# A change to a kernel

A Trainium2 kernel in Tile for eight cores. Each change is traced through the code before it is run; then its result is given, and at the end why.

## The inputs

From the reference program:

~~~python
D_MODEL = 1024
BATCH = 1
SEQ = 1024
DEPTH = 1
ATTN_WIDTH = D_MODEL // 2
SSM_WIDTH = D_MODEL - ATTN_WIDTH
HEAD_DIM = 64
N_Q_HEADS = ATTN_WIDTH // HEAD_DIM
N_KV_HEADS = 2
Q_PER_KV = N_Q_HEADS // N_KV_HEADS
KV_WIDTH = N_KV_HEADS * HEAD_DIM
WINDOW = 128
BLOCK = 128
SSM_GROUP = 16
N_SSM_GROUPS = SSM_WIDTH // SSM_GROUP
STATE = 64
D_FF = 4 * D_MODEL
IN_WIDTH = ATTN_WIDTH + 2 * KV_WIDTH + SSM_WIDTH
N_MOD = 6
EPS = 1e-6
NEG_INF = -1e30
DT_MIN = 1e-3
DT_MAX = 1e-1
kernel_name = "hymba_swa_s5_sqrelu_adaln"
_drawn_inputs = setup_float32
def setup_float32(seed: int = 0) -> dict:
    key = jax.random.key(0)
    ks = jax.random.split(key, 32)
    f32 = jnp.float32
    def nrm(k, shape, scale):
        return jax.random.normal(k, shape, f32) * scale
    def gain(k, shape):
        return 1.0 + 0.05 * jax.random.normal(k, shape, f32)
    L, G, P, C = DEPTH, N_SSM_GROUPS, STATE, SSM_GROUP
    n_idx = jnp.arange(P, dtype=f32)[None, None, :]
    return {
        "x": nrm(ks[0], (BATCH, SEQ, D_MODEL), 1.0),
        "c": nrm(ks[1], (BATCH, D_MODEL), 1.0),
        "w_ada": nrm(ks[2], (L, D_MODEL, N_MOD * D_MODEL), 0.5 * D_MODEL ** -0.5),
        "b_ada": nrm(ks[3], (L, N_MOD * D_MODEL), 0.02),
        "pre_mix_g": gain(ks[4], (L, D_MODEL)),
        "w_in": nrm(ks[5], (L, D_MODEL, IN_WIDTH), D_MODEL ** -0.5),
        "attn_sinks": nrm(ks[6], (L, N_Q_HEADS), 0.5),
        "lam_re": -0.5 * jnp.exp(0.05 * jax.random.normal(ks[7], (L, G, P), f32)),
        "lam_im": math.pi * n_idx + 0.01 * jax.random.normal(ks[8], (L, G, P), f32),
        "log_dt": jax.random.uniform(ks[9], (L, G), f32, math.log(DT_MIN), math.log(DT_MAX)),
        "b_re": nrm(ks[10], (L, G, P, C), (2.0 * C) ** -0.5),
        "b_im": nrm(ks[11], (L, G, P, C), (2.0 * C) ** -0.5),
        "c_re": nrm(ks[12], (L, G, C, P), (2.0 * P) ** -0.5 * 4.0),
        "c_im": nrm(ks[13], (L, G, C, P), (2.0 * P) ** -0.5 * 4.0),
        "d_skip": nrm(ks[14], (L, SSM_WIDTH), 1.0),
        "w_glu": nrm(ks[15], (L, SSM_WIDTH, SSM_WIDTH), SSM_WIDTH ** -0.5),
        "b_glu": nrm(ks[16], (L, SSM_WIDTH), 0.02),
        "attn_out_g": gain(ks[17], (L, ATTN_WIDTH)),
        "ssm_out_g": gain(ks[18], (L, SSM_WIDTH)),
        "w_out": nrm(ks[19], (L, D_MODEL, D_MODEL), D_MODEL ** -0.5),
        "post_mix_g": gain(ks[20], (L, D_MODEL)),
        "pre_mlp_g": gain(ks[21], (L, D_MODEL)),
        "w_mlp_in": nrm(ks[22], (L, D_MODEL, D_FF), D_MODEL ** -0.5),
        "w_mlp_out": nrm(ks[23], (L, D_FF, D_MODEL), D_FF ** -0.5),
        "post_mlp_g": gain(ks[24], (L, D_MODEL)),
    }
def setup_float32(seed=0):
    import zlib
    import numpy as np
    out = dict(_drawn_inputs(seed))
    spreads = {}
    factors = {'pre_mix_g': 3.466,
     'attn_sinks': 3.321,
     'lam_re': 8.0,
     'b_glu': 8.0,
     'attn_out_g': 5.806,
     'ssm_out_g': 5.423,
     'post_mix_g': 3.548,
     'pre_mlp_g': 3.499,
     'post_mlp_g': 4.282}
    for name, (base, spread) in spreads.items():
        noise = np.random.default_rng([zlib.crc32(name.encode()), seed]).standard_normal(out[name].shape)
        drawn = base * np.exp(spread * noise) if base else spread * noise
        out[name] = __import__('jax').numpy.asarray(drawn.astype(out[name].dtype))
    for name, factor in factors.items():
        out[name] = (out[name] * factor).astype(out[name].dtype)
    return out
def setup_inputs():
    return {k: jnp.asarray(v).astype(jnp.bfloat16) for k, v in setup_float32(0).items()}
~~~

## The kernel

This version passes the check below. Parts that the changes do not touch are left out, as marked.

~~~python
import math
import numpy as np
import concourse.bass as bass
from concourse import mybir
from concourse.libnrt import (
    PhysicalAddress,
    get_dma_mask_from_physical,
    logical_to_physical_core_id,
)
BF = mybir.dt.bfloat16
F32 = mybir.dt.float32
OP = mybir.AluOpType
AF = mybir.ActivationFunctionType
ET = mybir.EngineType
AX = mybir.AxisListType
EPS = 1e-6
GROUPS = [list(range(8))]
MAGIC = 12582912.0
WARM = (3, 6, 0, 0, 0, 3, 0, 0, 0, 3)
TWO_PI = 6.2831850
def input_shard_spec():
    all8 = ("core_a", "core_b", "hbm")
    return {
        "c": (None, all8),
        "w_ada": (None, all8, None),
        "lam_re": (None, all8, None),
        "lam_im": (None, all8, None),
        "log_dt": (None, all8),
        "b_re": (None, all8, None, None),
        "b_im": (None, all8, None, None),
        "c_re": (None, all8, None, None),
        "c_im": (None, all8, None, None),
        "d_skip": (None, all8),
        "w_mlp_in": (None, None, "hbm"),
        "w_mlp_out": (None, "hbm", None),
    }
def phys_of(logical, node_id):
    return logical_to_physical_core_id(logical, node_id, trn_type="TRN2")
def nbits(mask):
    return bin(mask).count("1")
def kernel(tc, ins, outs):
    from contextlib import ExitStack
    nc = tc.nc
    out = outs[0]
    V, S, G, PE, SY = nc.vector, nc.scalar, nc.gpsimd, nc.tensor, nc.sync
    pm_np = np.zeros((8, 1), dtype=np.float32)
    pm_np[0, 0] = 1e33
    pm_dram = nc.inline_tensor(pm_np, name="pm_tab")
    with ExitStack() as es:
        es.enter_context(nc.allow_non_contiguous_dma(reason="small parameter vectors"))
        es.enter_context(nc.allow_low_precision(reason="bf16 operands"))
        sb = es.enter_context(tc.sbuf_pool(name="sb", bufs=1))
        ps = es.enter_context(tc.psum_pool(name="ps", bufs=1))
        def st(shape, dt, name, tag=None):
            if tag:
                return sb.tile(shape, dt, name=name, tag=tag)
            return sb.tile(shape, dt, name=name)
        def one(dt=F32, n=512):
            return ps.tile([128, n], dt, name="p1", tag="p1", bufs=7)
        modp = st([128, 48], F32, "modp")
        moda = st([128, 8, 48], F32, "moda")
        u_sb = st([128, 512], BF, "u_sb")
        ux = st([128, 8, 64], BF, "ux")
        kvo = st([128, 256], BF, "kvo")
# ... lines 65 to 86 left out
        def load(o, i, after=None):
            d = SY.dma_start(out=o, in_=i)
            if len(bulk) >= 4:
                tc.add_manual_dep(d.ins, bulk[-4].ins.name, sync_dep, reason="few loads in flight")
            if after is not None:
                tc.add_manual_dep(d.ins, after.ins.name, sync_dep, reason="exchange first")
            bulk.append(d)
        xo = st([128, 1024], BF, "xo")
        c_col = st([128, 1], BF, "c_col")
        SY.dma_start(out=c_col[:], in_=ins["c"][0, :].unsqueeze(1))
        wa0 = st([128, 2048], BF, "wa0", "wa0")
        load(wa0[:, 0:1024], ins["w_ada"][0, :, 0:1024])
# ... lines 99 to 103 left out
        S.dma_start(out=lamr[0:4, 0:64], in_=ins["lam_re"][0, :, :])
        S.dma_start(out=lamr[4:8, 0:64], in_=ins["lam_im"][0, :, :])
        ldt = st([128, 4], BF, "ldt")
        S.dma_start(out=ldt[:], in_=ins["log_dt"][0, :].partition_broadcast(128))
        vrow = st([56, 128], BF, "vrow")
        S.dma_start(out=vrow[0:48, :], in_=ins["b_ada"][0].rearrange("(r c) -> r c", c=128))
        S.dma_start(out=vrow[48:56, :], in_=ins["pre_mix_g"][0].rearrange("(r c) -> r c", c=128))
# ... lines 111 to 116 left out
        G.affine_select(out=ident[:], in_=ident[:], pattern=[[-1, 128]], compare_op=OP.is_equal, fill=0.0, base=0, channel_multiplier=1)
        jj = st([128, 18], F32, "jj")
        G.iota(jj[:, 0:9], pattern=[[1, 9]], base=0, channel_multiplier=0, allow_small_or_imprecise_dtypes=True)
        G.iota(jj[:, 9:18], pattern=[[-1, 9]], base=8, channel_multiplier=0, allow_small_or_imprecise_dtypes=True)
        kk = st([128, 128], F32, "kk")
        G.iota(kk[:], pattern=[[1, 128]], base=0, channel_multiplier=0, allow_small_or_imprecise_dtypes=True)
        bst = st([128, 2, 4, 16], BF, "bst")
        G.dma_start(out=bst[0:64, 0], in_=ins["b_re"][0].rearrange("g p c -> p g c"))
        G.dma_start(out=bst[64:128, 0], in_=ins["b_im"][0].rearrange("g p c -> p g c"))
        crows = st([64, 2, 128], BF, "crows")
        G.dma_start(out=crows[:, 0, 0:64], in_=ins["c_re"][0].rearrange("g c p -> (g c) p"))
        G.dma_start(out=crows[:, 0, 64:128], in_=ins["c_im"][0].rearrange("g c p -> (g c) p"))
        dsk = st([16, 4], BF, "dsk")
        G.dma_start(out=dsk[:], in_=ins["d_skip"][0].rearrange("(g c) -> c g", c=16))
        base = st([128, 256], F32, "base")
        G.iota(base[:], pattern=[[-1, 256]], base=128, channel_multiplier=1, allow_small_or_imprecise_dtypes=True)
        G.affine_select(out=base[:], in_=base[:], pattern=[[-1, 256]], compare_op=OP.is_ge, fill=1e33, base=128, channel_multiplier=1)
        G.affine_select(out=base[:], in_=base[:], pattern=[[1, 256]], compare_op=OP.is_ge, fill=1e33, base=-1, channel_multiplier=-1)
        eps = st([128, 1], F32, "eps")
        V.memset(eps[:], EPS)
        mhalf = st([128, 1], F32, "mhalf")
        V.memset(mhalf[:], -0.5)
        onef = st([128, 1], F32, "onef")
        V.memset(onef[:], 1.0)
# ... lines 141 to 160 left out
        V.tensor_copy(out=idsw[:, 0:64], in_=ident[:, 64:128])
        V.tensor_copy(out=idsw[:, 64:128], in_=ident[:, 0:64])
        rep = st([16, 128], BF, "rep")
        V.tensor_copy(out=rep[:].rearrange("p (s c) -> p s c", s=8), in_=ident[0:16, 0:16].unsqueeze(1).to_broadcast([16, 8, 16]))
        def rstd_pool(mean):
            t = sb.tile([128, 1], F32, name="rs_t", tag="rs_t", bufs=4)
            G.tensor_scalar(out=t[:], in0=mean, scalar1=1.0, scalar2=EPS, op0=OP.mult, op1=OP.add)
            r = sb.tile([128, 1], F32, name="rs_r", tag="rs_r", bufs=8)
            G.tensor_tensor(out=r[:], in0=t[:], in1=mhalf[:], op=OP.pow)
            return r
        def rstd_act(r, mean, bias=None):
            S.activation(out=r[:], in_=mean, func=AF.Abs_reciprocal_sqrt, scale=1.0, bias=eps[:] if bias is None else bias)
            return r
        wps = ps.tile([128, 512], F32, name="warm", tag="warm", bufs=1)
        def warm(n, cols=512):
            for _ in range(n):
                PE.matmul(out=wps[:, 0:cols], lhsT=ones[:], rhs=wsrc[:, 0:cols], start=True, stop=True)
        def junk(eng="a"):
            return sb.tile([128, 1024], BF, name="jk" + eng, tag="jk" + eng, bufs=1)
        def small(n, name):
            return st([128, n], F32, name)
        def diag(r, scale=None, eng=V):
            d = sb.tile([128, 128], BF, name="dgr", tag="dgr", bufs=2)
            if scale is None:
                eng.tensor_scalar(out=d[:], in0=ident[:], scalar1=r[:], scalar2=None, op0=OP.mult)
            else:
                eng.tensor_scalar(out=d[:], in0=ident[:], scalar1=r[:], scalar2=scale, op0=OP.mult, op1=OP.mult)
            return d
        cth = small(1, "cth")
        S.activation(out=cth[:], in_=c_col[:], func=AF.Exp, scale=-1.0)
        V.tensor_copy(out=lamr[:, 64:128], in_=lamr[:, 0:64])
        V.tensor_scalar(out=cth[:], in0=cth[:], scalar1=1.0, scalar2=None, op0=OP.add)
        V.reciprocal(out=cth[:], in_=cth[:])
        c_act = st([128, 1], BF, "c_act")
        V.tensor_tensor(out=c_act[:], in0=cth[:], in1=c_col[:], op=OP.mult)
        dt = small(4, "dt")
        S.activation(out=dt[:], in_=ldt[:], func=AF.Exp)
        warm(WARM[0])
        pv = one(BF, 1024)
        PE.transpose(out=pv[:, 64:72], in_=lamr[:], identity=ident[0:8, 0:8])
        pmod = one()
        for j in range(16):
            if j == 8:
                pvr = one(BF, 1024)
                PE.transpose(out=pvr[:, 0:56], in_=vrow[:], identity=ident[0:56, 0:56])
            PE.matmul(out=pmod[:, j:j + 1], lhsT=wa0[:, 128 * j:128 * j + 128], rhs=c_act[:], start=True, stop=True)
        warm(WARM[1])
        lam = small(8, "lam")
        V.tensor_copy(out=lam[:], in_=pv[:, 64:72])
# ... lines 210 to 213 left out
        V.tensor_tensor(out=dd[:], in0=lam2, in1=lam2, op=OP.mult)
        V.tensor_tensor(out=dd[:, 0], in0=dd[:, 0], in1=dd[:, 1], op=OP.add)
        lrd = small(4, "lrd")
        fq = small(4, "fq")
        V.tensor_tensor(out=lrd[:], in0=lr, in1=dt[:], op=OP.mult)
        V.scalar_tensor_tensor(out=fq[:], in0=li, scalar=1.0 / (2.0 * math.pi), in1=dt[:], op0=OP.mult, op1=OP.mult)
        V.reciprocal(out=dd[:, 0], in_=dd[:, 0])
        mg = st([128, 4, 18], F32, "mg")
        V.tensor_tensor(out=mg[:], in0=lrd[:].unsqueeze(2).to_broadcast([128, 4, 18]), in1=jj[:].unsqueeze(1).to_broadcast([128, 4, 18]), op=OP.mult)
        def frac(eng, t, tmp):
            eng.tensor_scalar(out=tmp, in0=t, scalar1=MAGIC, scalar2=MAGIC, op0=OP.add, op1=OP.subtract)
            eng.tensor_tensor(out=t, in0=t, in1=tmp, op=OP.subtract)
        V.tensor_tensor(out=il[:], in0=lam2, in1=dd[:, 0].unsqueeze(1).to_broadcast([128, 2, 4]), op=OP.mult)
        tmp4 = small(4, "tmp4")
        vc = small(88, "vc")
        frac(V, fq[:], tmp4[:])
        V.tensor_scalar(out=vc[:, 0:48], in0=pvr[:, 0:48], scalar1=0.125, scalar2=None, op0=OP.mult)
        S.activation(out=mg[:], in_=mg[:], func=AF.Exp)
        an = st([128, 2, 4, 18], F32, "an")
        ant = st([128, 2, 4, 18], F32, "ant")
        f8 = small(4, "f8")
        V.tensor_tensor(out=an[:, 0], in0=fq[:].unsqueeze(2).to_broadcast([128, 4, 18]), in1=jj[:].unsqueeze(1).to_broadcast([128, 4, 18]), op=OP.mult)
        V.tensor_scalar(out=f8[:], in0=fq[:], scalar1=8.0, scalar2=None, op0=OP.mult)
        V.tensor_scalar(out=an[:, 1], in0=an[:, 0], scalar1=0.25, scalar2=None, op0=OP.add)
        modp_ready = V.tensor_tensor(out=modp[:, 0:16], in0=pmod[:, 0:16], in1=vc[:, 0:16], op=OP.add)
        inc = cc.remote_dma_broadcast_einops(moda[:, :, 0:16], modp[:, 0:16], remote_sem=s_mod0, repeat="R p f -> S p R f")
        cc.wait_inc(s_mod0, inc, acquire=[moda[:, :, 0:16]])
# ... lines 241 to 243 left out
        mx2 = small(2, "mx2")
        S.activation(out=junk()[:, 0:512], in_=xo[:, 0:512], func=AF.Square, scale=1.0 / 32.0, accum_out=mx2[:, 0:1])
        V.scalar_tensor_tensor(out=junk("v")[:, 0:512], in0=xo[:, 512:1024], scalar=1.0 / 1024.0, in1=xo[:, 512:1024], op0=OP.mult, op1=OP.mult, accum_out=mx2[:, 1:2])
        mxe = small(1, "mxe")
        S.activation(out=mxe[:], in_=mx2[:, 0:1], func=AF.Identity, bias=eps[:])
        ro = small(1, "ro")
        S.activation(out=ro[:], in_=mx2[:, 1:2], func=AF.Ln, bias=mxe[:])
        S.activation(out=ro[:], in_=ro[:], func=AF.Exp, scale=-0.5)
        V.tensor_scalar(out=ant[:], in0=an[:], scalar1=MAGIC, scalar2=MAGIC, op0=OP.add, op1=OP.subtract)
        V.tensor_copy(out=crows[:, 1, 0:64], in_=crows[:, 0, 64:128])
        V.tensor_copy(out=crows[:, 1, 64:128], in_=crows[:, 0, 0:64])
        V.tensor_tensor(out=an[:], in0=an[:], in1=ant[:], op=OP.subtract)
        cs = [st([128, 4, 128], F32, "cs%d" % i) for i in range(2)]
        cst = st([128, 2, 4, 128], F32, "cst", "ta")
        G.tensor_tensor(out=cs[0][:], in0=f8[:].unsqueeze(2).to_broadcast([128, 4, 128]), in1=kk[:].unsqueeze(1).to_broadcast([128, 4, 128]), op=OP.mult)
        V.tensor_copy(out=vc[:, 48:56], in_=pvr[:, 48:56])
        S.preload_act_table_set("trig_and_small")
        do = diag(ro)
        S.activation(out=an[:], in_=an[:], func=AF.Sin, scale=TWO_PI)
        for q in (1, 3):
# ... lines 264 to 279 left out
        xTo = [one(), one(F32, 128), one(F32, 384)]
        def part(k):
            return (0, k) if k < 4 else (1, 0) if k == 4 else (2, k - 5)
        for k in range(8):
# ... lines 284 to 286 left out
        PE.matmul(out=pmisc[:, 0:64], lhsT=idsw[:], rhs=bst[:, 0].rearrange("p g c -> p (g c)"), start=True, stop=True)
        PE.matmul(out=pmisc[:, 128:192], lhsT=crows[:, 0, :], rhs=ident[0:64, 0:64], start=True, stop=True)
        PE.matmul(out=pmisc[:, 192:256], lhsT=crows[:, 1, :], rhs=ident[0:64, 0:64], start=True, stop=True)
        warm(WARM[2])
        mod = small(48, "mod")
        V.tensor_reduce(out=mod[:, 0:16], in_=moda[:, :, 0:16].rearrange("p r f -> p f r"), axis=AX.X, op=OP.add)
        a1 = small(8, "a1")
        V.scalar_tensor_tensor(out=a1[:], in0=mod[:, 8:16], scalar=1.0, in1=vc[:, 48:56], op0=OP.add, op1=OP.mult)
        V.tensor_scalar(out=cst[:, 0], in0=cs[0][:], scalar1=MAGIC, scalar2=MAGIC, op0=OP.add, op1=OP.subtract)
        G.tensor_tensor(out=cs[0][:], in0=cs[0][:], in1=cst[:, 0], op=OP.subtract)
        hTa = st([128, 5, 128], BF, "hTa")
        hTb = st([128, 3, 128], BF, "hTb")
        def hTo(k):
            return hTa[:, k] if k < 5 else hTb[:, k - 5]
        def mod_dve(dst, src, k, a, b):
            V.tensor_scalar(out=dst, in0=src, scalar1=a[:, k:k + 1], scalar2=b, op0=OP.mult, op1=OP.add)
        def mod_act(dst, src, k, a, b):
            S.activation(out=dst, in_=src, func=AF.Identity, scale=a[:, k:k + 1], bias=b)
        for k in range(8):
            i, o = part(k)
            (mod_dve if k < 5 else mod_act)(hTo(k), xTo[i][:, 128 * o:128 * o + 128], k, a1, mod[:, k:k + 1])
        V.tensor_scalar(out=bst[:, 1].rearrange("p g c -> p (g c)"), in0=pmisc[:, 0:64], scalar1=dn, scalar2=None, op0=OP.mult)
        ca = st([128, 4, 16], F32, "ca")
        cb = st([128, 4, 16], F32, "cb")
        S.activation(out=ca[:].rearrange("p g c -> p (g c)"), in_=pmisc[:, 128:192], func=AF.Copy, scale=up)
        S.activation(out=cb[:].rearrange("p g c -> p (g c)"), in_=pmisc[:, 192:256], func=AF.Copy, scale=-1.0)
        KO = (0, 4, 1, 5, 2, 6, 3, 7)
        pu = [one(F32, 256), one(F32, 256)]
        for i, k in enumerate((0, 5, 1, 6, 2, 7, 3, 4)):
            for hf in range(2):
                PE.matmul(out=pu[hf][:], lhsT=hTo(k), rhs=w_in[:, k, 768 + 256 * hf:1024 + 256 * hf], start=(i == 0), stop=(i == 7))
        PE.matmul(out=pmisc[:, 64:68], lhsT=rep[:], rhs=dsk[:], start=True, stop=True)
        pw = st([128, 2, 4, 18], F32, "pw")
        V.tensor_tensor(out=pw[:], in0=an[:], in1=mg[:].unsqueeze(1).to_broadcast([128, 2, 4, 18]), op=OP.mult)
        pI, pR = pw[:, 0], pw[:, 1]
        qd = st([128, 2, 4, 8], F32, "qd")
        V.tensor_tensor(out=qd[:], in0=pw[:, :, :, 9:17], in1=pw[:, :, :, 10:18], op=OP.subtract)
        qx = st([128, 2, 2, 4, 8], F32, "qx")
        for i in range(2):
            V.tensor_tensor(out=qx[:, i], in0=qd[:], in1=il[:, i].unsqueeze(1).unsqueeze(3).to_broadcast([128, 2, 4, 8]), op=OP.mult)
        qq = st([128, 2, 4, 8], F32, "qq")
        V.tensor_tensor(out=qq[:, 1], in0=qx[:, 0, 1], in1=qx[:, 1, 0], op=OP.add)
        V.tensor_tensor(out=qq[:, 0], in0=qx[:, 0, 0], in1=qx[:, 1, 1], op=OP.subtract)
        uv = u_sb[:].rearrange("p (r c g) -> p r g c", r=8, g=4)
        S.copy(out=uv[:, 4:8], in_=pu[1][:].rearrange("p (r g c) -> p r g c", r=4, g=4))
        u_ready = S.copy(out=uv[:, 0:4], in_=pu[0][:].rearrange("p (r g c) -> p r g c", r=4, g=4))
        S.activation(out=cst[:, 1], in_=cs[0][:], func=AF.Sin, scale=0.5 * TWO_PI)
        S.activation(out=cs[0][:], in_=cs[0][:], func=AF.Sin, scale=sgt)
        nt = st([128, 2, 4, 9, 16], F32, "nt", "nt")
        B9 = [128, 4, 9, 16]
        def cg(t):
            return t[:].unsqueeze(2).to_broadcast(B9)
        def pg(i):
            return pw[:, i, :, 0:9].unsqueeze(3).to_broadcast(B9)
        G.tensor_tensor(out=nt[:, 0], in0=cg(ca), in1=pg(1), op=OP.mult)
        inc = cc.remote_dma_broadcast_einops(
# ... lines 343 to 345 left out
        G.tensor_tensor(out=nt[:, 1], in0=cg(cb), in1=pg(0), op=OP.mult)
        G.tensor_tensor(out=nd[:, :, 7:16, :], in0=nt[:, 0], in1=nt[:, 1], op=OP.add)
        for q in range(2, 4):
            load(w_in[:, 2 * q:2 * q + 2, 0:512], wiv[:, 2 * q:2 * q + 2, 0:512], after=u_ready if q == 2 else None)
        wa1 = st([128, 4096], BF, "wa1", "te")
        for q in range(4):
            load(wa1[:, 1024 * q:1024 * q + 1024], ins["w_ada"][0, :, 2048 + 1024 * q:3072 + 1024 * q])
        wout = st([128, 8, 1024], BF, "wout")
        wov = ins["w_out"][0].rearrange("(k p) n -> p k n", p=128)
        wgl = st([128, 4, 512], BF, "wgl")
# ... lines 356 to 358 left out
        for q in (4, 5):
            load(wout[:, q], wov[:, q])
        B4 = [128, 4, 8, 16]
        wt2 = st([128, 2, 4, 8, 16], F32, "wt2", "td2")
        def bsj(k):
            return bst[:, k].unsqueeze(2).to_broadcast(B4)
        def pwj(i):
            return qq[:, i].unsqueeze(3).to_broadcast(B4)
        wb = st([128, 4, 128], BF, "wb")
        V.tensor_tensor(out=wt2[:, 0], in0=bsj(0), in1=pwj(1), op=OP.mult)
        V.tensor_tensor(out=wt2[:, 1], in0=bsj(1), in1=pwj(0), op=OP.mult)
        V.tensor_tensor(out=wb[:].rearrange("p g (s c) -> p g s c", s=8), in0=wt2[:, 0], in1=wt2[:, 1], op=OP.add)
        dgd = st([128, 4, 128], BF, "dgd")
        dskf = small(4, "dskf")
        S.copy(out=dskf[:], in_=pmisc[:, 64:68])
        pkv = one()
        for k in range(8):
            PE.matmul(out=pkv[:, 0:128], lhsT=w_in[:, k, 512:640], rhs=hTo(k), start=(k == 0), stop=(k == 7))
        for k in range(8):
            PE.matmul(out=pkv[:, 128:256], lhsT=hTo(k), rhs=w_in[:, k, 640:768], start=(k == 0), stop=(k == 7))
        S.copy(out=kvo[:], in_=pkv[:, 0:256])
# ... lines 380 to 388 left out
        qT = st([128, 4, 128], BF, "qT")
        pq = one()
        def query(ks):
            for k in ks:
                for h in range(4):
                    PE.matmul(out=pq[:, 128 * h:128 * h + 128], lhsT=w_in[:, k, 128 * h:128 * h + 128], rhs=hTo(k), start=(k == 0 and h == 0), stop=(k == 7 and h == 3))
        query((0, 1))
        query((2, 3))
        warm(WARM[3])
        pux = one(BF, 512)
        uxf = ux[:].rearrange("p s c -> p (s c)")
        for g in range(4):
            PE.transpose(out=pux[:, 128 * g:128 * g + 128], in_=uxf[:, bass.ds(g, 128, step=4)], identity=ident[:])
        ug = st([128, 4, 128], BF, "ug")
        S.copy(out=ug[:].rearrange("p g k -> p (g k)"), in_=pux[:])
        S.activation(out=cst[:, 0], in_=cst[:, 1], func=AF.Square)
        S.activation(out=cs[1][:], in_=cst[:, 0], func=AF.Identity, scale=-2.0, bias=onef[:])
        m12 = st([128, 2, 4, 128], BF, "m12", "m12")
        pwt = one(BF, 512)
        for g in range(4):
            PE.transpose(out=pwt[:, 128 * g:128 * g + 128], in_=wb[:, g], identity=ident[:])
        V.tensor_copy(out=m12[:, 1].rearrange("p g (h n) -> p g h n", h=2)[:, :, 0], in_=pwt[:].rearrange("p (g h n) -> p g h n", g=4, h=2)[:, :, 1])
        V.tensor_copy(out=m12[:, 1].rearrange("p g (h n) -> p g h n", h=2)[:, :, 1], in_=pwt[:].rearrange("p (g h n) -> p g h n", g=4, h=2)[:, :, 0])
        V.tensor_copy(out=m12[:, 0].rearrange("p g n -> p (g n)"), in_=pwt[:])
        V.tensor_copy(out=bb[:, :, 7, :], in_=wb[:, :, 112:128])
        for g in range(4):
            S.activation(out=dgd[:, g], in_=ident[:], func=AF.Copy, scale=dskf[:, g:g + 1])
        pS = [one(), one()]
        gi = st([128, 2, 512], F32, "gi", "nt")
        for i in (1, 0):
            for g in range(4):
                PE.matmul(out=pS[i][:, 128 * g:128 * g + 128], lhsT=m12[:, i, g], rhs=ug[:, g], start=True, stop=True)
        for i in (1, 0):
            V.tensor_tensor(out=gi[:, i], in0=pS[i][:], in1=cs[1 - i][:].rearrange("p g k -> p (g k)"), op=OP.mult)
        V.tensor_tensor(out=gi[:, 0], in0=gi[:, 0], in1=gi[:, 1], op=OP.add)
        dec = st([128, 4, 128], F32, "dec", "ti")
        G.tensor_copy(out=dec[:], in_=mg[:, :, 8:9].to_broadcast([128, 4, 128]))
        G.memset(dec[:, :, 0:1], 0.0)
        gs = st([128, 4, 128], F32, "gs", "tj")
        V.tensor_tensor_scan(out=gs[:].rearrange("p g k -> p (g k)"), data0=dec[:].rearrange("p g k -> p (g k)"), data1=gi[:, 0], initial=0.0, op0=OP.mult, op1=OP.add)
        V.tensor_tensor(out=p12[0][:, :, 1:128], in0=gs[:, :, 0:127], in1=cs[1][:, :, 0:127], op=OP.mult)
        V.tensor_tensor(out=p12[1][:, :, 1:128], in0=gs[:, :, 0:127], in1=cs[0][:, :, 0:127], op=OP.mult)
        bias = st([128, 8, 256], BF, "bias", "tc")
        G.tensor_scalar(out=base[:, 0:128], in0=base[:, 0:128], scalar1=1.0, scalar2=pm[:], op0=OP.mult, op1=OP.add)
        for h in range(8):
            G.tensor_scalar(out=bias[:, h // 4 * 4 + h % 2 * 2 + h // 2 % 2, :], in0=base[:], scalar1=-8.0 * 2.0 ** (-(h + 1)), scalar2=0.0, op0=OP.mult, op1=OP.add)
        n2 = st([128, 4, 128], BF, "n2")
        pn2 = one()
        PE.matmul(out=pn2[:].rearrange("p (g n) -> p g n", g=4), lhsT=idsw[:], rhs=nd[:, :, 8:16, :].rearrange("p g b c -> p g (b c)"), start=True, stop=True)
        query(range(4, 8))
        kS = st([128, 256], BF, "kS")
        pks = one(F32, 256)
        PE.matmul(out=pks[:, 128:256], lhsT=idsw[:], rhs=kvo[:, 0:128], start=True, stop=True)
        PE.matmul(out=pks[:, 0:128], lhsT=idsw[:], rhs=kvp[:, 0:128], start=True, stop=True)
        S.copy(out=qT[:].rearrange("p h t -> p (h t)"), in_=pq[:])
        S.copy(out=kS[:], in_=pks[:])
        S.copy(out=n2[:].rearrange("p g n -> p (g n)"), in_=pn2[:])
        ptm = one()
        for g in range(4):
            bbf = bb[:, g].rearrange("p b c -> p (b c)")
            ndf = nd[:, g].rearrange("p b c -> p (b c)")
            for s in range(8):
                o = (7 - s) * 16
                PE.matmul(out=ptm[:, 128 * g + 16 * s:128 * g + 128], lhsT=bbf[:, o:o + 128], rhs=ndf[:, 112:240 - 16 * s], start=(g == 0 and s == 0), stop=False)
            PE.matmul(out=ptm[:, 128 * g:128 * g + 128], lhsT=ident[:], rhs=dgd[:, g], start=False, stop=(g == 3))
        tm = st([128, 4, 128], BF, "tm")
        S.copy(out=tm[:].rearrange("p g n -> p (g n)"), in_=ptm[:])
        S.preload_act_table_set("gelu_apprx_tanh_and_others")
        snf = small(8, "snf")
        V.tensor_copy(out=snf[:], in_=snk[:])
# ... lines 459 to 463 left out
        def score_bias(j):
            sc = [one(), one()]
            scs.append(sc)
            for e in range(2):
                PE.matmul(out=sc[e][:], lhsT=ident[:], rhs=bias[:, 4 * j + 2 * e:4 * j + 2 * e + 2, :].rearrange("p f k -> p (f k)"), start=True, stop=False)
        def scores(j, e):
            for f in range(2):
                for b in range(2):
                    src = (kvo if b else kvp)[64 * e:64 * e + 64, 0:128] if e == j else kS[64 * e:64 * e + 64, 128 * b:128 * b + 128]
                    o = 256 * f + 128 * b
                    PE.matmul(out=scs[j][e][:, o:o + 128], lhsT=qT[64 * e:64 * e + 64, 2 * j + f, :], rhs=src, start=False, stop=(f == 1 and b == 1))
        def row_max(j):
            sl = slice(4 * j, 4 * j + 4)
            for e in range(2):
                V.tensor_reduce(out=rmax[:, 4 * j + e:4 * j + 4:2], in_=scs[j][e][:].rearrange("p (f k) -> p f k", f=2), axis=AX.X, op=OP.max)
            V.scalar_tensor_tensor(out=negm[:, sl], in0=rmax[:, sl], scalar=0.125, in1=snf[:, sl], op0=OP.mult, op1=OP.max)
            V.tensor_scalar(out=negm[:, sl], in0=negm[:, sl], scalar1=-1.0, scalar2=None, op0=OP.mult)
        def exps(j, hs):
            for h in hs:
                hh = 4 * j + h
                S.activation(out=probs[j][:, h, :], in_=scs[j][h % 2][:, 256 * (h // 2):256 * (h // 2) + 256], func=AF.Exp, scale=0.125, bias=negm[:, hh:hh + 1], accum_out=den[:, hh:hh + 1])
        py = one()
        def chunk_out(i):
            for g in range(4):
                lhs = (ug[:, g], p12[0][:, g], p12[1][:, g])[i]
                rhs = (tm[:, g], nd[:, g, 8:16, :].rearrange("p b c -> p (b c)"), n2[:, g])[i]
                PE.matmul(out=py[:, 128 * g:128 * g + 128], lhsT=lhs, rhs=rhs, start=(i == 0 and g == 0), stop=(i == 2 and g == 3))
        score_bias(0)
        scores(0, 0)
# ... lines 493 to 497 left out
        scores(1, 1)
        z_ready = S.activation(out=z_sb[:].rearrange("p t (g c) -> p g t c", g=4), in_=py[:].rearrange("p (g t c) -> p g t c", g=4, t=8), func=AF.Gelu_apprx_tanh)
        S.preload_act_table_set("exp_and_others")
        inc = cc.remote_dma_broadcast_einops(
# ... lines 502 to 504 left out
        for q in (6, 7, 0, 1, 2, 3):
            load(wout[:, q], wov[:, q], after=z_ready if q == 6 else None)
        w1 = st([128, 8, 2048], BF, "w1")
        w1v = ins["w_mlp_in"][0].rearrange("(k p) n -> p k n", p=128)
        for q in range(4):
            for kq in range(4):
                load(w1[:, 2 * kq:2 * kq + 2, 512 * q:512 * q + 512], w1v[:, 2 * kq:2 * kq + 2, 512 * q:512 * q + 512])
        w2v = ins["w_mlp_out"][0].rearrange("(k p) n -> p k n", p=128)
        w2a = st([128, 8, 1024], BF, "w2a")
        for q in range(8):
            load(w2a[:, q], w2v[:, q])
        w2b = st([128, 8, 1024], BF, "w2b", "w_in")
        for q in range(8):
            load(w2b[:, q], w2v[:, 8 + q])
        row_max(0)
        row_max(1)
        exps(0, range(4))
        pmod2 = one()
        for j in range(32):
            PE.matmul(out=pmod2[:, j:j + 1], lhsT=wa1[:, 128 * j:128 * j + 128], rhs=c_act[:], start=True, stop=True)
        PE.matmul(out=pmod2[:, 64:96], lhsT=vrow2[0:32, :], rhs=ident[0:32, 0:32], start=True, stop=True)
        V.tensor_tensor(out=modp[:, 16:48], in0=pmod2[:, 0:32], in1=vc[:, 16:48], op=OP.add)
        V.tensor_copy(out=vc[:, 56:88], in_=pmod2[:, 64:96])
        inc = cc.remote_dma_broadcast_einops(moda[:, :, 16:48], modp[:, 16:48], remote_sem=s_mod1, repeat="R p f -> S p R f")
        cc.wait_inc(s_mod1, inc, acquire=[moda[:, :, 16:48]])
        warm(WARM[5])
        pzt = one(BF, 512)
        for k in range(4):
            PE.transpose(out=pzt[:, 128 * k:128 * k + 128], in_=zt[:, 128 * k:128 * k + 128], identity=ident[:])
        zT = st([128, 4, 128], BF, "zT")
        V.tensor_copy(out=zT[:].rearrange("p k t -> p (k t)"), in_=pzt[:])
        warm(WARM[4])
        C2 = (slice(0, 256), slice(256, 512))
        pgl = [one(F32, 256), one(F32, 256)]
        for hf in range(2):
            PE.matmul(out=pgl[hf][:], lhsT=ones[0:1, :], rhs=bgl[:, C2[hf]], start=True, stop=False)
            for k in range(4):
                PE.matmul(out=pgl[hf][:], lhsT=zT[:, k], rhs=wgl[:, k, C2[hf]], start=False, stop=(k == 3))
        th = [st([128, 256], F32, "th%d" % hf, ("ti", "tj")[hf]) for hf in range(2)]
        sm = st([128, 512], BF, "sm")
        sss = small(3, "sss")
        def glu(hf):
            S.activation(out=th[hf][:], in_=pgl[hf][:], func=AF.Tanh, scale=0.5)
            V.scalar_tensor_tensor(out=sm[:, C2[hf]], in0=th[hf][:], scalar=1.0, in1=zt[:, C2[hf]], op0=OP.add, op1=OP.mult)
            V.scalar_tensor_tensor(out=junk("v")[:, C2[hf]], in0=sm[:, C2[hf]], scalar=0.25 / 512.0, in1=sm[:, C2[hf]], op0=OP.mult, op1=OP.mult, accum_out=sss[:, hf:hf + 1])
        exps(1, (0, 1))
        glu(0)
        exps(1, (2,))
        glu(1)
        G.tensor_tensor(out=sss[:, 2:3], in0=sss[:, 0:1], in1=sss[:, 1:2], op=OP.add)
        rz = rstd_pool(sss[:, 2:3])
        exps(1, (3,))
        esk = small(8, "esk")
        V.tensor_tensor(out=esk[:], in0=snf[:], in1=negm[:], op=OP.add)
        S.activation(out=esk[:], in_=esk[:], func=AF.Exp)
        pT = [st([128, 4, 2, 128], BF, "pT%d" % q, ("wa0", "ta")[q]) for q in range(2)]
        def probs_T(q):
            pp = one(BF, 1024)
            for i in range(8):
                h, b = i // 2, i % 2
                PE.transpose(out=pp[:, 128 * i:128 * i + 128], in_=probs[q][:, h, 128 * b:128 * b + 128], identity=ident[:])
            (S.copy if q else V.tensor_copy)(out=pT[q][:].rearrange("p h b t -> p (h b t)"), in_=pp[:])
        probs_T(0)
        probs_T(1)
        V.tensor_reduce(out=mod[:, 16:48], in_=moda[:, :, 16:48].rearrange("p r f -> p f r"), axis=AX.X, op=OP.add)
        gg = st([128, 2, 8], F32, "gg")
        V.tensor_tensor(out=gg[:, 0], in0=mod[:, 16:24], in1=vc[:, 56:64], op=OP.mult)
        V.tensor_tensor(out=gg[:, 1], in0=mod[:, 40:48], in1=vc[:, 72:80], op=OP.mult)
        a2 = small(8, "a2")
        V.scalar_tensor_tensor(out=a2[:], in0=mod[:, 32:40], scalar=1.0, in1=vc[:, 64:72], op0=OP.add, op1=OP.mult)
        dg = [st([128, 8, 128], BF, "dg%d" % i) for i in range(2)]
        def gate_diag(i):
            G.tensor_tensor(out=dg[i][:], in0=ident[:].unsqueeze(1).to_broadcast([128, 8, 128]), in1=gg[:, i].unsqueeze(2).to_broadcast([128, 8, 128]), op=OP.mult)
        gate_diag(0)
        gate_diag(1)
        warm(WARM[8])
        grow = [[st([128, 512], BF, "grow%d%d" % (i, hf), "h%d%d" % (i, hf)) for hf in range(2)] for i in range(2)]
        def gate_row(i):
            for hf in range(2):
                pg_ = one()
                PE.matmul(out=pg_[:], lhsT=ones[:], rhs=dg[i][:, 4 * hf:4 * hf + 4].rearrange("p k t -> p (k t)"), start=True, stop=True)
                S.copy(out=grow[i][hf][:], in_=pg_[:])
        S.preload_act_table_set("abs_reciprocal_sqrt_and_small")
        hdT = [st([128, 4, 128], BF, "hdT%d" % i) for i in range(2)]
        def heads_mm(src, d_):
            pp = one()
            for k in range(4):
                PE.matmul(out=pp[:, 128 * k:128 * k + 128], lhsT=src[:, 128 * k:128 * k + 128], rhs=d_[:], start=True, stop=True)
            return pp
        def heads_gain(part, pp):
            g0 = 80 + 4 * part
            V.tensor_tensor(out=hdT[part][:], in0=pp[:].rearrange("p (k t) -> p k t", k=4), in1=vc[:, g0:g0 + 4].unsqueeze(2).to_broadcast([128, 4, 128]), op=OP.mult)
        dz = diag(rz, 0.5)
        V.tensor_tensor(out=den[:], in0=den[:], in1=esk[:], op=OP.add)
        V.reciprocal(out=den[:], in_=den[:])
        warm(WARM[6])
        def project(part, half=None):
            heads = hdT[part]
            for hf in ((0, 1) if half is None else (half,)):
                for k in range(4):
                    PE.matmul(out=pmx[hf][:], lhsT=heads[:, k], rhs=wout[:, 4 * part + k, 512 * hf:512 * hf + 512], start=(part == 1 and k == 0), stop=(part == 0 and k == 3))
        ph1 = heads_mm(sm, dz)
        heads_gain(1, ph1)
        po = one()
        for h in range(8):
            for b in range(2):
                vsrc = kvo if b else kvp
                PE.matmul(out=po[:, 64 * h:64 * h + 64], lhsT=pT[h // 4][:, h % 4, b, :], rhs=vsrc[:, 128 + 64 * (h // 4):192 + 64 * (h // 4)], start=(b == 0), stop=(b == 1))
        att = st([128, 8, 64], BF, "att")
        V.tensor_tensor(out=att[:], in0=po[:].rearrange("p (h d) -> p h d", h=8), in1=den[:].unsqueeze(2).to_broadcast([128, 8, 64]), op=OP.mult)
        attf = att[:].rearrange("p h d -> p (h d)")
        ssa = small(1, "ssa")
        S.activation(out=junk()[:, 0:512], in_=attf, func=AF.Square, scale=512.0 ** -0.5, accum_out=ssa[:])
        ra = rstd_act(small(1, "ra"), ssa[:])
        pmx = [one(), one()]
        project(1, 0)
        gate_row(0)
        warm(WARM[7])
        ph0 = heads_mm(attf, diag(ra))
        heads_gain(0, ph0)
        project(1, 1)
        project(0)
        H = (slice(0, 512), slice(512, 1024))
        sq = st([128, 2], F32, "sq")
        t1 = [st([128, 512], BF, "t1%d" % hf, ("ug", "qT")[hf]) for hf in range(2)]
        for i in range(2):
            V.tensor_copy(out=h2o[i][:, :, 128], in_=mod[:, 24 + 4 * i:28 + 4 * i])
        ph = [one(), one()]
        for k in range(8):
            PE.matmul(out=ph[k // 4][:, 128 * (k % 4):128 * (k % 4) + 128], lhsT=xo[:, 128 * k:128 * k + 128], rhs=ident[:], start=(k % 4 == 0), stop=False)
        def sum_acc(hf):
            S.activation(out=junk()[:, 0:512], in_=pmx[hf][:], func=AF.Square, scale=1.0 / 32.0, accum_out=sq[:, hf:hf + 1])
        def gated(hf):
            V.tensor_tensor(out=t1[hf][:], in0=pmx[hf][:], in1=grow[0][hf][:], op=OP.mult)
        sum_acc(0)
        gated(0)
        sum_acc(1)
        sb0 = small(1, "sb0")
        V.tensor_scalar(out=sb0[:], in0=sq[:, 0:1], scalar1=EPS, scalar2=None, op0=OP.add)
        rm = rstd_act(small(1, "rm"), sq[:, 1:2], sb0[:])
        gated(1)
        dm = diag(rm)
        warm(WARM[9])
        for k in range(8):
            PE.matmul(out=ph[k // 4][:, 128 * (k % 4):128 * (k % 4) + 128], lhsT=t1[k // 4][:, 128 * (k % 4):128 * (k % 4) + 128], rhs=dm[:], start=False, stop=(k % 4 == 3))
        for k in range(4):
            V.tensor_scalar(out=h2o[0][:, k, 0:128], in0=ph[0][:, 128 * k:128 * k + 128], scalar1=a2[:, k:k + 1], scalar2=None, op0=OP.mult)
        for k in range(4, 8):
            S.activation(out=h2o[1][:, k - 4, 0:128], in_=ph[1][:, 128 * (k - 4):128 * (k - 4) + 128], func=AF.Copy, scale=a2[:, k:k + 1])
        def to_partner(pairs):
            for arm in tc.SwitchCoreId([ET.Pool], n=128):
                pa = PhysicalAddress.from_phys(arm.pa.phys ^ 1)
                for dst, src, sem in pairs:
                    cc.remote_dma(dst, src, remote_sem=sem, pid=pa.pnc, routing_id=pa.rid, dma_engine_mask=0xFFFF)
            for dst, src, sem in pairs:
                cc.wait_inc(sem, 16, acquire=[dst])
        to_partner([(h2p[:, 0:4], h2o[0][:], s_h2a), (h2p[:, 4:8], h2o[1][:], s_h2b)])
        x1 = [st([128, 512], BF, "x1%d" % hf, ("n2", "tm")[hf]) for hf in range(2)]
        ssx = st([128, 2], F32, "ssx")
        for hf in range(2):
            V.scalar_tensor_tensor(out=x1[hf][:], in0=t1[hf][:], scalar=rm[:], in1=xo[:, H[hf]], op0=OP.mult, op1=OP.add)
            S.activation(out=junk()[:, 0:512], in_=x1[hf][:], func=AF.Square, scale=1.0 / 32.0, accum_out=ssx[:, hf:hf + 1])
        xb0 = small(1, "xb0")
        V.tensor_scalar(out=xb0[:], in0=ssx[:, 0:1], scalar1=EPS, scalar2=None, op0=OP.add)
        r1 = rstd_act(small(1, "r1"), ssx[:, 1:2], xb0[:])
        d1 = diag(r1)
        act = st([128, 16, 256], BF, "act", "te")
        shf = st([128, 16], F32, "shf")
        def mlp1(b, fs):
            w = 128 if b else 129
            pa_ = one()
            for j, f in enumerate(fs):
                for i, k in enumerate(KO):
                    rhs = h2p[:, k, 0:128] if b else h2o[k // 4][:, k % 4]
                    PE.matmul(out=pa_[:, w * j:w * j + w], lhsT=w1[:, k, 128 * f:128 * f + 128], rhs=rhs, start=(i == 0), stop=(i == 7))
            return pa_
        pend = []
        def hidden(b, fs, pa_):
            n, w = len(fs), 128 if b else 129
            v = pa_[:, 0:w * n].rearrange("p (f t) -> p f t", f=n)
            if not b:
                V.tensor_copy(out=shf[:, fs[0]:fs[0] + n], in_=v[:, :, 128])
            m = sb.tile([128, 4, 128], F32, name="hm", tag="cs%d" % (fs[-1] // 3 % 2), bufs=1)
            V.tensor_tensor(out=m[:, 0:n], in0=v[:, :, 0:128], in1=(r1p if b else r1b)[:].unsqueeze(1).to_broadcast([128, n, 128]), op=OP.mult)
            rl = sb.tile([128, 4, 128], F32, name="rl", tag="rl", bufs=2)
            for j, f in enumerate(fs):
                S.activation(out=rl[:, j], in_=m[:, j], func=AF.Relu, bias=shf[:, f:f + 1])
            squares()
            pend.append((b, fs, rl))
        def squares():
            for b, fs, rl in pend:
                n = len(fs)
                V.tensor_tensor(out=act[:, fs[0]:fs[0] + n, 128 * b:128 * b + 128], in0=rl[:, 0:n], in1=rl[:, 0:n], op=OP.mult)
            pend.clear()
        groups = [list(range(3 * i, min(3 * i + 3, 16))) for i in range(6)]
        late = []
        for gi_, fs in enumerate(groups):
            late.append((fs, mlp1(0, fs)))
            if gi_ == 1:
                prow = one(F32, 128)
                PE.matmul(out=prow[:], lhsT=ones[:], rhs=d1[:], start=True, stop=True)
                V.tensor_copy(out=r1b[:], in_=prow[:])
                to_partner([(r1p[:], r1b[:], s_r)])
            if gi_ >= 1:
                for fs_, pa_ in late:
                    hidden(0, fs_, pa_)
                late = []
        gate_row(1)
        for i in range(4):
            fs = list(range(4 * i, 4 * i + 4))
            hidden(1, fs, mlp1(1, fs))
        squares()
        def mlp2(acc, b, c0, n, first):
            for f in range(16):
                PE.matmul(out=acc[:], lhsT=act[:, f, 128 * b:128 * b + 128], rhs=(w2a if f < 8 else w2b)[:, f % 8, c0:c0 + n], start=(first and f == 0), stop=(f == 15))
        fsend = [st([128, 512], BF, "fsend%d" % hf, ("dgd", "wb")[hf]) for hf in range(2)]
        for hf, sem in ((0, s_fa), (1, s_fb)):
            pf = one()
            mlp2(pf, 1, 512 * hf, 512, True)
            V.tensor_copy(out=fsend[hf][:], in_=pf[:])
            to_partner([(frecv[:, H[hf]], fsend[hf][:], sem)])
# ... lines 726 to 728 left out
        ssf = st([128, 4], F32, "ssf")
        for i, (c0, n) in enumerate(pieces):
            pf = one(F32, n)
            if i == 2:
                PE.matmul(out=pf[:], lhsT=ident[:], rhs=frecv[:, c0:c0 + n], start=True, stop=False)
            mlp2(pf, 0, c0, n, i < 2)
            src = pf[:]
            if i < 2:
                src = fa[:, c0:c0 + n]
                V.tensor_tensor(out=src, in0=pf[:], in1=frecv[:, c0:c0 + n], op=OP.add)
            S.activation(out=junk()[:, 0:n], in_=src, func=AF.Square, scale=1.0 / 32.0, accum_out=ssf[:, i:i + 1])
            if i == 1:
                V.scalar_tensor_tensor(out=ssf[:, 3:4], in0=ssf[:, 0:1], scalar=EPS, in1=ssf[:, 1:2], op0=OP.add, op1=OP.add)
            if i == 2:
                rf = rstd_act(small(1, "rf"), ssf[:, 2:3], ssf[:, 3:4])
            V.tensor_tensor(out=tf[c0 // 512][:, c0 % 512:c0 % 512 + n], in0=src, in1=grow[1][c0 // 512][:, c0 % 512:c0 % 512 + n], op=OP.mult)
        for hf in range(2):
            V.scalar_tensor_tensor(out=fin[hf][:], in0=tf[hf][:], scalar=rf[:], in1=x1[hf][:], op0=OP.mult, op1=OP.add)
        orow = out[0].rearrange("(r p) (h d) -> p r h d", p=128, h=2)
        for arm in tc.SwitchCoreId([ET.Pool, ET.SP, ET.Activation], n=512):
# ... lines 749 to 751 left out
            if rank:
                mask = get_dma_mask_from_physical(arm.pa.phys, root)
                for hf in range(2):
                    cc.remote_dma(gath[:, rank - 1, hf], fin[hf][:], remote_sem=s_g[4 * hf + (rank - 1) // 2], pid=pa.pnc, routing_id=pa.rid, dma_engine_mask=mask)
            else:
                SY.dma_start(out=orow[:, 0, 0], in_=fin[0][:])
                S.dma_start(out=orow[:, 0, 1], in_=fin[1][:])
                for hf in range(2):
                    for i in range(4):
                        rs = [r for r in (2 * i + 1, 2 * i + 2) if r < 8]
                        total = sum(nbits(get_dma_mask_from_physical(phys_of(arm.logical + r, arm.node_id_4), root)) for r in rs)
                        cc.wait_inc(s_g[4 * hf + i], total, acquire=[gath[:, rs[0] - 1:rs[-1], hf]])
                        (S if i % 2 else SY).dma_start(out=orow[:, rs[0]:rs[-1] + 1, hf], in_=gath[:, rs[0] - 1:rs[-1], hf])
~~~

## The check

Each version is built for the chip and then run in the instruction-level simulator with its race detector on. The run must end, and the outputs must be finite and agree with the reference within bounds. A version can fail by a data race, a semaphore race, a deadlock, NaN or inf, wrong values, a read of memory that it has not written, or a refusal by the build. The simulator fills memory that was never written with NaN and refuses most reads of bytes that still belong to an earlier tile. Tile gives a tile its slot at its first write; tiles of one tag take their slots in the order in which the code first writes them, while other ready work may be reordered; a deadlock over slots is found when the kernel is built.

## Change 1, to the kernel above

~~~diff
--- before.py
+++ after.py
@@ -16,7 +16,7 @@
 EPS = 1e-6
 GROUPS = [list(range(8))]
 MAGIC = 12582912.0
-WARM = (3, 6, 0, 0, 0, 3, 0, 0, 0, 3)
+WARM = (3, 6, 0, 0, 0, 3, 0, 0, 3, 3)
 TWO_PI = 6.2831850
 def input_shard_spec():
     all8 = ("core_a", "core_b", "hbm")
@@ -551,8 +551,10 @@
         glu(0)
         exps(1, (2,))
         glu(1)
-        G.tensor_tensor(out=sss[:, 2:3], in0=sss[:, 0:1], in1=sss[:, 1:2], op=OP.add)
-        rz = rstd_pool(sss[:, 2:3])
+        G.tensor_scalar(out=sss[:, 2:3], in0=sss[:, 0:1], scalar1=1.0, scalar2=EPS, op0=OP.mult, op1=OP.add)
+        rz = small(1, "rz")
+        G.scalar_tensor_tensor(out=rz[:], in0=sss[:, 1:2], scalar=sss[:, 2:3], in1=mhalf[:], op0=OP.add, op1=OP.pow)
+        dz = diag(rz, 0.5)
         exps(1, (3,))
         esk = small(8, "esk")
         V.tensor_tensor(out=esk[:], in0=snf[:], in1=negm[:], op=OP.add)
@@ -585,24 +587,26 @@
                 PE.matmul(out=pg_[:], lhsT=ones[:], rhs=dg[i][:, 4 * hf:4 * hf + 4].rearrange("p k t -> p (k t)"), start=True, stop=True)
                 S.copy(out=grow[i][hf][:], in_=pg_[:])
         S.preload_act_table_set("abs_reciprocal_sqrt_and_small")
-        hdT = [st([128, 4, 128], BF, "hdT%d" % i) for i in range(2)]
+        hdT = [st([128, 2, 128], BF, "hdT%d" % i) for i in range(2)]
+        hdTb = [st([128, 2, 128], BF, "hdTb%d" % i) for i in range(2)]
         def heads_mm(src, d_):
-            pp = one()
+            pp = [one(F32, 256), one(F32, 256)]
             for k in range(4):
-                PE.matmul(out=pp[:, 128 * k:128 * k + 128], lhsT=src[:, 128 * k:128 * k + 128], rhs=d_[:], start=True, stop=True)
+                PE.matmul(out=pp[k // 2][:, 128 * (k % 2):128 * (k % 2) + 128], lhsT=src[:, 128 * k:128 * k + 128], rhs=d_[:], start=True, stop=True)
             return pp
         def heads_gain(part, pp):
             g0 = 80 + 4 * part
-            V.tensor_tensor(out=hdT[part][:], in0=pp[:].rearrange("p (k t) -> p k t", k=4), in1=vc[:, g0:g0 + 4].unsqueeze(2).to_broadcast([128, 4, 128]), op=OP.mult)
-        dz = diag(rz, 0.5)
+            V.tensor_tensor(out=hdT[part][:, 0:2], in0=pp[0][:].rearrange("p (k t) -> p k t", k=2), in1=vc[:, g0:g0 + 2].unsqueeze(2).to_broadcast([128, 2, 128]), op=OP.mult)
+            for k in (2, 3):
+                S.activation(out=hdTb[part][:, k - 2], in_=pp[1][:, 128 * (k - 2):128 * (k - 2) + 128], func=AF.Copy, scale=vc[:, g0 + k:g0 + k + 1])
         V.tensor_tensor(out=den[:], in0=den[:], in1=esk[:], op=OP.add)
         V.reciprocal(out=den[:], in_=den[:])
         warm(WARM[6])
-        def project(part, half=None):
-            heads = hdT[part]
-            for hf in ((0, 1) if half is None else (half,)):
-                for k in range(4):
-                    PE.matmul(out=pmx[hf][:], lhsT=heads[:, k], rhs=wout[:, 4 * part + k, 512 * hf:512 * hf + 512], start=(part == 1 and k == 0), stop=(part == 0 and k == 3))
+        def project(part, q, ks=range(4)):
+            c0, n = acc_cols[q]
+            for k in ks:
+                lhs = (hdT if k < 2 else hdTb)[part][:, k % 2]
+                PE.matmul(out=pmx[q][:], lhsT=lhs, rhs=wout[:, 4 * part + k, c0:c0 + n], start=(part == 1 and k == 0), stop=(part == 0 and k == 3))
         ph1 = heads_mm(sm, dz)
         heads_gain(1, ph1)
         po = one()
@@ -616,33 +620,38 @@
         ssa = small(1, "ssa")
         S.activation(out=junk()[:, 0:512], in_=attf, func=AF.Square, scale=512.0 ** -0.5, accum_out=ssa[:])
         ra = rstd_act(small(1, "ra"), ssa[:])
-        pmx = [one(), one()]
+        acc_cols = ((0, 512), (512, 256), (768, 256))
+        pmx = [one(F32, n) for c0, n in acc_cols]
         project(1, 0)
-        gate_row(0)
-        warm(WARM[7])
+        project(1, 1)
         ph0 = heads_mm(attf, diag(ra))
         heads_gain(0, ph0)
-        project(1, 1)
-        project(0)
+        project(1, 2)
+        gate_row(0)
+        for q in range(3):
+            project(0, q)
         H = (slice(0, 512), slice(512, 1024))
-        sq = st([128, 2], F32, "sq")
+        sq = st([128, 4], F32, "sq")
         t1 = [st([128, 512], BF, "t1%d" % hf, ("ug", "qT")[hf]) for hf in range(2)]
         for i in range(2):
             V.tensor_copy(out=h2o[i][:, :, 128], in_=mod[:, 24 + 4 * i:28 + 4 * i])
         ph = [one(), one()]
         for k in range(8):
             PE.matmul(out=ph[k // 4][:, 128 * (k % 4):128 * (k % 4) + 128], lhsT=xo[:, 128 * k:128 * k + 128], rhs=ident[:], start=(k % 4 == 0), stop=False)
-        def sum_acc(hf):
-            S.activation(out=junk()[:, 0:512], in_=pmx[hf][:], func=AF.Square, scale=1.0 / 32.0, accum_out=sq[:, hf:hf + 1])
-        def gated(hf):
-            V.tensor_tensor(out=t1[hf][:], in0=pmx[hf][:], in1=grow[0][hf][:], op=OP.mult)
+        def sum_acc(q):
+            S.activation(out=junk()[:, 0:acc_cols[q][1]], in_=pmx[q][:], func=AF.Square, scale=1.0 / 32.0, accum_out=sq[:, q:q + 1])
+        def gated(q):
+            c0, n = acc_cols[q]
+            hf, o = c0 // 512, c0 % 512
+            V.tensor_tensor(out=t1[hf][:, o:o + n], in0=pmx[q][:], in1=grow[0][hf][:, o:o + n], op=OP.mult)
         sum_acc(0)
         gated(0)
         sum_acc(1)
-        sb0 = small(1, "sb0")
-        V.tensor_scalar(out=sb0[:], in0=sq[:, 0:1], scalar1=EPS, scalar2=None, op0=OP.add)
-        rm = rstd_act(small(1, "rm"), sq[:, 1:2], sb0[:])
         gated(1)
+        V.scalar_tensor_tensor(out=sq[:, 3:4], in0=sq[:, 0:1], scalar=EPS, in1=sq[:, 1:2], op0=OP.add, op1=OP.add)
+        sum_acc(2)
+        rm = rstd_act(small(1, "rm"), sq[:, 2:3], sq[:, 3:4])
+        gated(2)
         dm = diag(rm)
         warm(WARM[9])
         for k in range(8):
~~~

### Trace

1. The diff, in its order.
   - `WARM[8]` goes from 0 to 3: three more matmuls into the `warm` bank.
   - The `rz` chain becomes two Pool instructions on `sss` and a new tile `rz`, and `dz = diag(rz, 0.5)` moves up (tag `dgr`, two slots).
   - `hdT` shrinks to [128, 2, 128] and `hdTb` is added. `heads_mm` returns two p1 tiles of 256 columns. `heads_gain` splits between Vector and Scalar. The old `dz` line goes.
   - `project(part, q, ks)` works on `acc_cols`.
   - `pmx` becomes three p1 tiles, calls are reordered, and `warm(WARM[7])` goes.
   - `sq` widens to four columns, `sum_acc` and `gated` run per piece, `sb0` goes, and `rm` takes its bias from `sq[:, 3:4]`.

2. Warm matmuls. `wps` has its own tag with one slot, so 7 p1 banks plus this one make 8. Each uses `start=True, stop=True`, and no printed line reads the result. The operands `ones` and `wsrc` already feed `warm(WARM[0])`. Nothing new can fail there.

3. The `rz` arithmetic. The first line gives `sss2 = sss0*1.0 + EPS`; the second gives `(sss1 + sss2) ^ -0.5`, because `mhalf` holds -0.5. The old chain gave `((sss0 + sss1)*1.0 + EPS) ^ -0.5`. These are equal up to rounding. `sss0` and `sss1` come from the `accum_out` in `glu(0)` and `glu(1)`, both above; `mhalf` is memset at the start. Column 2 is written before the second line reads it, and Tile supplies the Pool-to-Pool wait.

4. Is `G.scalar_tensor_tensor` with `op1=OP.pow` legal? All operands are [128, 1] F32 in SBUF, so the no-PSUM rule for Pool holds. Pool already ran pow in the old `rstd_pool`. The Trainium skill does not say whether this two-operator form is accepted on Pool. This remains a risk of refusal, with no printed line showing a refusal.

5. `dz` moved up. Calls on `dgr` run `do`, `dz`, `diag(ra)`, `dm`, `d1`, in the same relative order. Two slots: `diag(ra)` follows the reads of `do`, `dm` follows the reads of `dz`. Can Vector waiting for `rz` close a cycle with Pool? Pool's `rz` needs only `glu`, while the later `gate_diag` waits for `gg`, which Vector computes after `dz`. The Pool `rz` instructions precede `gate_diag` in the code, so the graph runs one way.

6. `heads_mm` by hand: k=0 writes pp[0] columns 0:128, k=1 pp[0] 128:256, k=2 pp[1] 0:128, k=3 pp[1] 128:256. Each tile takes a padded bank. The second `start=True` in a bank clears bits and not data, and nothing accumulates, so both blocks survive.

7. `heads_gain`: Vector reads pp[0] with `vc[:, g0:g0+2]`; Scalar reads pp[1] with `scale=vc[:, g0+k:g0+k+1]`. For part 1, g0=84, so k=3 uses column 87, the last of 88. Part 0 uses 80 to 83. `vc[:, 56:88]` is filled from `pmod2[:, 64:96]` earlier. Vector and Scalar touch different banks, so the PSUM collision rule is not engaged. Output index k-2 gives 0 and 1, in range. A Copy with a pointer scale already appears in the `dgd` line.

8. `project`: k=0,1 take `hdT[part][:, 0]` and `[:, 1]`; k=2,3 take `hdTb[part][:, 0]` and `[:, 1]`. These match the writes. `acc_cols` is bound before the first call. Columns are 0:512, 512:768, 768:1024 of `wout`, whose 1024 columns are covered once.

9. Accumulation groups. `pmx[q]` starts at part 1, k=0 and stops at part 0, k=3. Up to three groups are open together, but in three banks. The Trainium skill's PSUM page gives the zero region of a starting matmul as its own 2 KiB bank, so one group's start cannot clear another's bits. Part 1 runs before part 0 for all of q=0,1,2.

10. p1 slots: can eight be needed at once with a cycle? First writes run ph1[0], ph1[1], po, pmx0, pmx1, ph0[0], ph0[1], pmx2, pg_, pg_, ph[0], ph[1]. At ph0[1], at most seven of this list are live. pmx2 needs one back: ph1 is freed by `heads_gain(1)`, which `project(1, 0)` already requires, and po by the `att` multiply, which ph0 requires.

11. Then the gate rows: pmx 3 + ph0 2 + pg_ 2 = 7. The pair `ph` needs ph0 or pg_ back; `heads_gain(0)` and `S.copy` free these and wait on no later tile. Afterwards pmx 3 + ph 2 stay, and the pmx tiles go after `sum_acc` and `gated`. The `mlp1` tiles come later. The count fits without a cycle.

12. `gate_row(0)` moved later: it still precedes `gated(0)`, which reads `grow[0][0]`. Its input `dg[0]` is written by `gate_diag(0)` far above. Tags `h00` and `h01` are first written in unchanged order among the printed lines.

13. `gated`: q=0 writes t1[0] 0:512; q=1 has hf=1, o=0 and writes t1[1] 0:256; q=2 has o=256 and writes t1[1] 256:512. Both tiles are full before the diagonal matmuls with `dm`. `sum_acc` and `gated` share a bank across Scalar and Vector; Tile's bank tracking serializes the two engines.

14. The norm: `sq3 = (sq0 + EPS) + sq1`, then `rm = rsqrt(sq2 + sq3)`. `sq0` and `sq1` come from `sum_acc(0)` and `sum_acc(1)` above that line, `sq2` just before `rm`. EPS counts once; each piece is squared with scale 1/32. No printed line still uses `sb0`.

15. Space: `hdT` plus `hdTb` is 2·512 + 2·512 = 2048 bytes per partition, as before. `rz` and two more `sq` columns are negligible, and `sb0` is gone.

16. Weighing: numbers, banks and slots hold. The riskiest new access is the three-way open accumulation beside ph0 and the gate rows, closed by `pmx = [one(F32, n) for c0, n in acc_cols]`, one bank each, and the seven-slot count. The remaining doubt is the Pool instruction form in step 4. The forecast is a pass.

Verdict before the run: it passes the check (chance of passing: 87 in 100).

### Result

The version was refused by the build.

~~~text
ValueError: I-871: Engine Pool is invalid for TensorScalarPtr instruction. Must be DVE. A scalar_tensor_tensor runs only on the Vector engine (DVE), and the compiler refuses the program. Use nc.vector.scalar_tensor_tensor
~~~

## Trying a fix

Step 4 left open whether Pool takes this form. I-871's TensorScalarPtr is the added line `G.scalar_tensor_tensor(out=rz[:], ...)`, the only printed one on Pool. A repair needs the same sum and power in Pool forms already built: `tensor_tensor` with add, then with pow on `mhalf`.

~~~diff
--- before.py
+++ after.py
@@ -554,5 +554,6 @@
         G.tensor_scalar(out=sss[:, 2:3], in0=sss[:, 0:1], scalar1=1.0, scalar2=EPS, op0=OP.mult, op1=OP.add)
         rz = small(1, "rz")
-        G.scalar_tensor_tensor(out=rz[:], in0=sss[:, 1:2], scalar=sss[:, 2:3], in1=mhalf[:], op0=OP.add, op1=OP.pow)
+        G.tensor_tensor(out=sss[:, 2:3], in0=sss[:, 2:3], in1=sss[:, 1:2], op=OP.add)
+        G.tensor_tensor(out=rz[:], in0=sss[:, 2:3], in1=mhalf[:], op=OP.pow)
         dz = diag(rz, 0.5)
         exps(1, (3,))
~~~

Both new Pool lines use the `tensor_tensor` form that the passing kernel had, with add and with pow, so the refused instruction is gone. The value stays (sss0 + EPS + sss1) to the power -0.5. No tile is added. What remains is a fault that the refusal hid, in the three `pmx` banks, the p1 order or the moved `dz`; the trace's seven-slot count leaves that unlikely. Chance of passing: 86 in 100.

The patched version passed the check.

The run confirms that the two `tensor_tensor` lines build and that the whole patched version passes; it was not run on a chip. The patch cures the fault. It gives up the fused instruction: `rz` again takes three Pool instructions after `glu(1)`, as many as before the change. The moved `dz` and the other hunks stay, but no run tested any of them alone. No other printed line needs this repair.

## Why change 1 failed

The deciding rule is that an engine has to have the instruction form, apart from its operators; it comes from the build's own message, which names the form and the one engine that takes it. Shapes, dtypes and memory do not enter into it. Before the change these lines were protected because the sum and the power were separate Pool instructions: a `tensor_tensor` add, then `tensor_scalar` and `tensor_tensor` inside `rstd_pool`.

On a chip. The build refuses this version, so no program exists and nothing reaches a chip.

The trace in hindsight. Step 4 picked out the right line and the right question. It then recorded "no printed line showing a refusal" and left the matter as a residual risk, so the forecast became a pass at 87. The support it offered was that "Pool already ran pow in the old `rstd_pool`". That showed the operator on Pool inside `tensor_tensor`, which says nothing about a different instruction.

The printed kernel carried a warning. Every printed `scalar_tensor_tensor` before the change is issued through `V`, while the Pool arithmetic printed is `tensor_tensor`, `tensor_scalar` and `tensor_copy`. Such a pattern does not state the rule, but it left the new call without any printed precedent.

Step 16 then weighed the doubts wrongly: it named the three-way open accumulation as the riskiest new access and put the instruction form of step 4 second, although that form was the one fault that the runs showed. The other hunks stand unchanged in the patched version, which passed; that supports the trace's conclusions about the banks and slots in steps 9 to 11.

To carry over. When a change moves arithmetic to another engine or fuses it there, check that the engine has the instruction itself, separately from its operators: a `scalar_tensor_tensor` is accepted only on the Vector engine, even where Pool already runs the same add and power through `tensor_tensor`.
